# A change to a kernel

A Trainium2 kernel in Tile for eight cores. Each change is traced through the code before it is run; then its result is given, and at the end why.

## The inputs

From the reference program:

~~~python
D_MODEL = 2048
BATCH = 1
SEQ = 1024
DEPTH = 1
MIX_W = D_MODEL
ATT_W = MIX_W // 2
HEAD_DIM = 128
N_ATT_HEADS = ATT_W // HEAD_DIM
CONV_W = MIX_W // 4
CONV_TAPS = 3
POOL_W = MIX_W - ATT_W - CONV_W
POOL_WINDOWS = (2, 4, 8, 16)
POOL_GROUP = POOL_W // len(POOL_WINDOWS)
Q_BLOCK = 128
LN_EPS = 1e-5
DEEPNORM_ALPHA = (2 * DEPTH) ** 0.25
DEEPNORM_BETA = (8 * DEPTH) ** -0.25
IN_WIDTHS = (ATT_W, ATT_W, ATT_W, ATT_W, N_ATT_HEADS,
             CONV_W, CONV_W, CONV_W, CONV_W, POOL_W, POOL_W)
IN_W = sum(IN_WIDTHS)
IN_SPLITS = tuple(sum(IN_WIDTHS[:i + 1]) for i in range(len(IN_WIDTHS) - 1))
kernel_name = "hybrid_fox_shortconv_pool_deepnorm"
_drawn_inputs = setup_float32
def setup_float32(seed: int = 0) -> dict:
    key = jax.random.key(0)
    ks = jax.random.split(key, 10)
    x = jax.random.normal(ks[0], (BATCH, SEQ, D_MODEL), jnp.float32)
    w_in = jax.random.normal(ks[1], (DEPTH, D_MODEL, IN_W), jnp.float32) * D_MODEL ** -0.5
    b_f = jax.random.uniform(ks[2], (DEPTH, N_ATT_HEADS), jnp.float32, 1.0, 4.0)
    conv_w = jax.random.normal(ks[3], (DEPTH, CONV_TAPS, CONV_W), jnp.float32) * CONV_TAPS ** -0.5
    pool_w = jax.random.normal(ks[4], (DEPTH, len(POOL_WINDOWS), POOL_GROUP, POOL_GROUP),
                               jnp.float32) * POOL_GROUP ** -0.5
    pool_scale = 1.0 + 0.1 * jax.random.normal(ks[5], (DEPTH, POOL_W), jnp.float32)
    w_out = jax.random.normal(ks[6], (DEPTH, MIX_W, D_MODEL), jnp.float32) * (
        MIX_W ** -0.5 * DEEPNORM_BETA)
    ln_g = 1.0 + 0.1 * jax.random.normal(ks[7], (DEPTH, D_MODEL), jnp.float32)
    ln_b = 0.02 * jax.random.normal(ks[8], (DEPTH, D_MODEL), jnp.float32)
    return {"x": x, "w_in": w_in, "b_f": b_f, "conv_w": conv_w, "pool_w": pool_w,
            "pool_scale": pool_scale, "w_out": w_out, "ln_g": ln_g, "ln_b": ln_b}
def setup_float32(seed=0):
    import zlib
    import numpy as np
    out = dict(_drawn_inputs(seed))
    spreads = {}
    factors = {'pool_scale': 4.361, 'ln_b': 2.873}
    for name, (base, spread) in spreads.items():
        noise = np.random.default_rng([zlib.crc32(name.encode()), seed]).standard_normal(out[name].shape)
        drawn = base * np.exp(spread * noise) if base else spread * noise
        out[name] = __import__('jax').numpy.asarray(drawn.astype(out[name].dtype))
    for name, factor in factors.items():
        out[name] = (out[name] * factor).astype(out[name].dtype)
    return out
def setup_inputs():
    return {k: jnp.asarray(v).astype(jnp.bfloat16) for k, v in setup_float32(0).items()}
~~~

## The kernel

This version passes the check below. Lines that stand in the diff are not repeated here, as marked.

~~~python
import numpy as np
import ml_dtypes
import concourse.bass as bass
import concourse.tile as tile
from concourse import mybir
BF = mybir.dt.bfloat16
F32 = mybir.dt.float32
ALU = mybir.AluOpType
ACTF = mybir.ActivationFunctionType
ALPHA = 2.0 ** 0.25
SCALE = 128 ** -0.5
NEG = -1.0e30
def input_shard_spec():
    return {}
def _tables():
    bf = ml_dtypes.bfloat16
    idt = np.arange(128)
    ident = np.eye(128, dtype=np.float32)
    upper = (idt[:, None] <= idt[None, :]).astype(np.float32)
    cb = np.concatenate([ident, upper, np.ones((128, 128), np.float32)], 1).astype(bf)
    mask = np.where(idt[None, :] <= idt[:, None], 0.0, NEG).astype(np.float32)
    group = (idt[:, None] % 32 == idt[None, :] % 32).astype(np.float32) * 0.25
    cf = np.concatenate([mask, group], 1).astype(np.float32)
    band = np.zeros((8, 128, 3, 128), np.float32)
    tp = idt[:, None]
    t = idt[None, :]
    for r in range(8):
        w = (2, 4, 8, 16)[r // 2]
        inw = (tp <= t) & (tp > t - w)
        band[r, :, 0] = inw / np.minimum(t + 1, w) - (tp == t)
        band[r, :, 1] = inw / float(w) - (tp == t)
        band[r, :, 2] = ((tp - 128) > t - w) / float(w)
    return cb, cf, band.reshape(8, 128, 384).astype(bf)
def kernel(tc, ins, outs):
    nc = tc.nc
    x, w_in, w_out = ins["x"], ins["w_in"], ins["w_out"]
    out = outs[0]
    cb_np, cf_np, band_np = _tables()
    cb_d = nc.inline_tensor(cb_np, name="cb_tab")
    cf_d = nc.inline_tensor(cf_np, name="cf_tab")
    band_d = nc.inline_tensor(band_np, name="band_tab")
    nc.scalar.preload_act_table_set("natural_log_exp_and_others")
    ps = nc.sync.partition_id()
    pa = nc.scalar.partition_id()
    w3 = w_in[0].rearrange("(k p) n -> p k n", p=128)
    with (
        tc.sbuf_pool(name="over", bufs=1) as ovp,
        tc.tile_pool(name="dr", bufs=1, space=bass.MemoryType.DRAM) as drp,
        tc.sbuf_pool(name="const", bufs=1) as cpool,
# ... lines 50 to 115 stand in the diff
        nat = cpool.tile([128, 8, 192], BF, name="nat")
# ... lines 117 to 195 stand in the diff
                hi = wp.tile([128, 1], BF, name="hi")
                nc.vector.tensor_copy(hi[:], nl[:])
                hif = wp.tile([128, 1], F32, name="hif")
# ... lines 199 to 208 stand in the diff
                if b == 0:
# ... lines 210 to 247 stand in the diff
                tg = wp.tile([128, 256], F32, name="tg", bufs=1)
                silu_div(tg[64:128], ec[64:128], a2[64:128, 0:256])
                o = p * 256
                nc.vector.tensor_mul(uT[64:128, o + 2:o + 258], a2[0:64, 0:256], c1[0:64, :])
                nc.vector.tensor_mul(tg[64:128], tg[64:128], c1[64:128, :])
                yc = wp.tile([128, 256], F32, name="yc", bufs=1)
                nc.vector.tensor_scalar(yc[64:128], uT[64:128, o:o + 256], cwf[64:128, 0:1], None, ALU.mult)
# ... lines 255 to 264 stand in the diff
                    c1 = min(nk, c0 + 512)
                    nc.tensor.matmul(s_ps[:, c0:c1], lhsT=qT[:, b * 128:(b + 1) * 128], rhs=kT[:, c0:c1], start=True, stop=True)
                s_sb = wp.tile([128, 1024], F32, name="ssb")
                mx = wp.tile([128, 2], F32, name="mx")
                if b > 0:
                    nc.vector.tensor_tensor_reduce(s_sb[:, 0:b * 128], s_ps[:, 0:b * 128], ncb[:, 0:b * 128], 1.0, NEG,
                                                   ALU.add, ALU.max, mx[:, 0:1])
                nc.vector.tensor_tensor_reduce(s_sb[:, b * 128:nk], s_ps[:, b * 128:nk], ncds[b][:], 1.0,
                                               mx[:, 0:1] if b > 0 else NEG, ALU.add, ALU.max, mx[:, 1:2])
                nm = wp.tile([128, 1], F32, name="nm")
                nc.vector.tensor_scalar(nm[:], mx[:, 1:2], -1.0, None, ALU.mult)
                pr = wp.tile([128, 1024], BF, name="pr")
                rs = wp.tile([128, 1], F32, name="rs")
                nc.scalar.activation(pr[:, 0:nk], s_sb[:, 0:nk], ACTF.Exp, bias=nm[:], accum_out=rs[:])
                rr = wp.tile([128, 1], F32, name="rr")
# ... lines 280 to 313 stand in the diff
                nc.vector.bn_stats(st[:], zt[:])
# ... lines 315 to 321 stand in the diff
                nc.vector.tensor_add(gs[:, 1:2], gs[:, 1:2], gs[:, 2:3])
                nc.vector.tensor_mul(gs[:, 3:4], gs[:, 0:1], gs[:, 0:1])
                nc.vector.tensor_sub(gs[:, 1:2], gs[:, 1:2], gs[:, 3:4])
                rstd = wp.tile([128, 1], F32, name="rstd")
                nc.scalar.activation(rstd[:], gs[:, 1:2], ACTF.Ln, bias=epst[:])
# ... lines 327 to 349 stand in the diff
~~~

## The check

Each version is built for the chip and then run in the instruction-level simulator with its race detector on. The run must end, and the outputs must be finite and agree with the reference within bounds. A version can fail by a data race, a semaphore race, a deadlock, NaN or inf, wrong values, a read of memory that it has not written, or a refusal by the build. The simulator fills memory that was never written with NaN and refuses most reads of bytes that still belong to an earlier tile. Tile gives a tile its slot at its first write; tiles of one tag take their slots in the order in which the code first writes them, while other ready work may be reordered; a deadlock over slots is found when the kernel is built. The race detector takes semaphore waits and drains, with what follows from them, as order. Queue order serves between TensorE's matmuls and transposes, except in the row-tile case below; on another engine it does not order a compute instruction's write after an earlier compute instruction's read, whatever the distance. It also counts as data races, when nothing orders them, two engines on one PSUM bank and 32-partition quadrant, reads included; two matmuls from different row tiles of one tiling mode into one bank and quadrant; and two Pool instructions in which different Q7 cores both read or both write the same 16 partitions, the cores being counted from each operand's start partition. A wait on an engine's compute instruction covers its earlier compute instructions. Most reads of SBUF or PSUM bytes last written under another tensor's name are refused, padding included.

## Change 1, to the kernel above

~~~diff
--- before.py
+++ after.py
@@ -50,66 +50,65 @@
         tc.sbuf_pool(name="work", bufs=2) as wp,
         tc.psum_pool(name="ps", bufs=1) as pp,
     ):
-        xT = [ovp.tile([128, 8, 16, 32], BF, name=f"xT{p}", offset=p * 8192) for p in range(4)]
-        yr = [cpool.tile([128, 8, 2, 32], BF, name=f"yr{p}") for p in range(4)]
-        og = [drp.tile([256, 2048], BF, name=f"og{p}") for p in range(4)]
+        yrA = [cpool.tile([128, 8, 32], BF, name=f"yrA{p}") for p in range(4)]
+        yrB = [cpool.tile([128, 8, 32], BF, name=f"yrB{p}") for p in range(4)]
+        ysA = [cpool.tile([128, 8, 32], BF, name=f"ysA{p}") for p in range(4)]
+        ysB = [cpool.tile([128, 8, 32], BF, name=f"ysB{p}") for p in range(4)]
+        og = [drp.tile([256, 2048], BF, name=f"og{p}") for p in range(3)]
+        ogs = cpool.tile([128, 8, 512], BF, name="ogs")
         xn = [cpool.tile([128, 16, 256], BF, name=f"xn{p}") for p in range(4)]
-        xsrc = cpool.tile([128, 4, 16, 32], BF, name="xsrc")
-        ysrc = [cpool.tile([128, 8, 2, 32], BF, name=f"ysrc{p}") for p in range(4)]
         osrc = [cpool.tile([128, 512], BF, name=f"osrc{p}") for p in range(4)]
-        xs = cpool.tile([128, 2048], BF, name="xs")
-        for p in range(4):
-            (eng, pid) = ((nc.sync, ps), (nc.scalar, pa))[p % 2]
-            eng.dma_start(out=xs[p * 32:(p + 1) * 32, :], in_=x[0, bass.ds(pid * 32 + p * 256, 32), :])
+        xs = [ovp.tile([128, 2048], BF, name=f"xs{b}", offset=b * 4096) for b in range(8)]
+        wpu = ovp.tile([128, 16, 128], BF, name="wpu", offset=32768)
+        wpuT = ovp.tile([128, 16, 128], BF, name="wpuT", offset=32768 + 4096)
+        wo = [ovp.tile([128, 8, 2048], BF, name="wo0", offset=0), ovp.tile([128, 8, 2048], BF, name="wo1", offset=32768)]
         cb = cpool.tile([128, 384], BF, name="cb")
-        nc.sync.dma_start(out=cb[:], in_=cb_d[:, :])
-        ident, upper, ones = cb[:, 0:128], cb[:, 128:256], cb[:, 256:384]
-        wpu = cpool.tile([128, 16, 128], BF, name="wpu")
+        cf = cpool.tile([128, 256], F32, name="cf")
         wnat = cpool.tile([128, 16, 257], BF, name="wnat")
-        nc.scalar.dma_start(out=wpu[:], in_=w3[:, :, bass.ds((pa // 2) * 128 + 6152, 128)])
-        nc.sync.dma_start(out=wnat[:, :, 0:128], in_=w3[:, :, bass.ds(ps * 128 + 2048, 128)])
-        pw = cpool.tile([128, 64], BF, name="pw")
-        nc.scalar.dma_start(out=pw[:], in_=ins["pool_w"][0, bass.ds(pa // 2, 1), :, bass.ds((pa % 2) * 64, 64)].rearrange("g c d -> (g c) d"))
-        psc = cpool.tile([128, 64], BF, name="psc")
-        nc.scalar.dma_start(out=psc[:], in_=ins["pool_scale"][0:1, bass.ds(pa * 64, 64)].broadcast_to([128, 64]))
-        nc.sync.dma_start(out=wnat[:, :, 192:256], in_=w3[:, :, bass.ds(ps * 64 + 6664, 64)])
-        nc.sync.dma_start(out=wnat[:, :, 256:257], in_=w3[:, :, bass.ds(ps + 4096, 1)])
         wq = cpool.tile([128, 16, 128], BF, name="wq")
         wk = cpool.tile([128, 16, 128], BF, name="wk")
         wg = cpool.tile([128, 16, 128], BF, name="wg")
         wc1 = cpool.tile([128, 16, 128], BF, name="wc1")
         wc2 = cpool.tile([128, 16, 128], BF, name="wc2")
+        pw = cpool.tile([128, 64], BF, name="pw")
+        psc = cpool.tile([128, 64], BF, name="psc")
+        bf_t = cpool.tile([128, 1], BF, name="bf_t")
+        band = cpool.tile([128, 384], BF, name="band")
+        cw = cpool.tile([128, 3], BF, name="cw")
+        xres = cpool.tile([128, 4, 512], BF, name="xres")
+        gb = cpool.tile([128, 2, 512], BF, name="gb")
+        ident, upper, ones = cb[:, 0:128], cb[:, 128:256], cb[:, 256:384]
+        maskt, grp = cf[:, 0:128], cf[:, 128:256]
+        def ldx(eng, b):
+            eng.dma_start(out=xs[b][:], in_=x[0, b * 128:(b + 1) * 128, :])
+        nc.scalar.dma_start(out=cb[:], in_=cb_d[:, :])
+        ldx(nc.sync, 0)
+        ldx(nc.scalar, 1)
+        nc.sync.dma_start(out=wk[:], in_=w3[:, :, bass.ds(ps * 128 + 1024, 128)])
+        ldx(nc.scalar, 2)
+        ldx(nc.sync, 3)
         nc.scalar.dma_start(out=wq[:], in_=w3[:, :, bass.ds(pa * 128, 128)])
-        nc.sync.dma_start(out=wk[:], in_=w3[:, :, bass.ds(ps * 128 + 1024, 128)])
-        bf_t = cpool.tile([128, 1], BF, name="bf_t")
-        nc.scalar.dma_start(out=bf_t[:], in_=ins["b_f"][0:1, bass.ds(pa, 1)].broadcast_to([128, 1]))
-        cf = cpool.tile([128, 256], F32, name="cf")
-        nc.scalar.dma_start(out=cf[:], in_=cf_d[:, :])
-        maskt, grp = cf[:, 0:128], cf[:, 128:256]
-        nc.scalar.dma_start(out=wg[:], in_=w3[:, :, bass.ds(pa * 128 + 3072, 128)])
+        nc.sync.dma_start(out=wpu[:], in_=w3[:, :, bass.ds((ps // 2) * 128 + 6152, 128)])
+        nc.scalar.dma_start(out=pw[:], in_=ins["pool_w"][0, bass.ds(pa // 2, 1), :, bass.ds((pa % 2) * 64, 64)].rearrange("g c d -> (g c) d"))
+        nc.scalar.dma_start(out=psc[:], in_=ins["pool_scale"][0:1, bass.ds(pa * 64, 64)].broadcast_to([128, 64]))
+        nc.sync.dma_start(out=wnat[:, :, 0:128], in_=w3[:, :, bass.ds(ps * 128 + 2048, 128)])
+        nc.sync.dma_start(out=wnat[:, :, 192:256], in_=w3[:, :, bass.ds(ps * 64 + 6664, 64)])
+        nc.sync.dma_start(out=wnat[:, :, 256:257], in_=w3[:, :, bass.ds(ps + 4096, 1)])
+        nc.sync.dma_start(out=bf_t[:], in_=ins["b_f"][0:1, bass.ds(ps, 1)].broadcast_to([128, 1]))
+        nc.sync.dma_start(out=cf[:], in_=cf_d[:, :])
+        nc.sync.dma_start(out=band[:], in_=band_d[bass.ds(ps, 1), :, :].rearrange("r p c -> (r p) c"))
+        nc.sync.dma_start(out=wg[:], in_=w3[:, :, bass.ds(ps * 128 + 3072, 128)])
         nc.sync.dma_start(out=wc1[:, :, 0:64], in_=w3[:, :, bass.ds(ps * 64 + 4616, 64)])
         nc.sync.dma_start(out=wc1[:, :, 64:128], in_=w3[:, :, bass.ds(ps * 64 + 4104, 64)])
+        nc.sync.dma_start(out=cw[64:128, :], in_=ins["conv_w"][0, :, bass.ds(ps * 64, 64)].rearrange("j c -> c j"))
         nc.sync.dma_start(out=wc2[:, :, 0:64], in_=w3[:, :, bass.ds(ps * 64 + 5128, 64)])
         nc.sync.dma_start(out=wc2[:, :, 64:128], in_=w3[:, :, bass.ds(ps * 64 + 5640, 64)])
-        band = cpool.tile([128, 384], BF, name="band")
-        nc.sync.dma_start(out=band[:], in_=band_d[bass.ds(ps, 1), :, :].rearrange("r p c -> (r p) c"))
-        cw = cpool.tile([128, 3], BF, name="cw")
-        nc.sync.dma_start(out=cw[64:128, :], in_=ins["conv_w"][0, :, bass.ds(ps * 64, 64)].rearrange("j c -> c j"))
-        xres = cpool.tile([128, 4, 512], BF, name="xres")
-        xv = x[0].rearrange("(p ri) d -> ri p d", p=4)
-        gb = cpool.tile([128, 2, 512], BF, name="gb")
-        for j in range(4):
-            nc.sync.dma_start(out=xres[j * 32:(j + 1) * 32], in_=xv[bass.ds(ps * 32, 32), :, j * 512:(j + 1) * 512])
-            nc.sync.dma_start(out=gb[j * 32:(j + 1) * 32, 0, :], in_=ins["ln_g"][0:1, j * 512:(j + 1) * 512].broadcast_to([32, 512]))
-            nc.sync.dma_start(out=gb[j * 32:(j + 1) * 32, 1, :], in_=ins["ln_b"][0:1, j * 512:(j + 1) * 512].broadcast_to([32, 512]))
-        wo = [ovp.tile([128, 8, 2048], BF, name="wo0", offset=0), cpool.tile([128, 8, 2048], BF, name="wo1")]
+        for b in range(4, 8):
+            ldx(nc.sync, b)
         wo_att = w_out[0, 0:1024, :].rearrange("(r p) n -> p r n", p=128)
         wo_cv = w_out[0, 1024:1536, :].rearrange("(r p) n -> p r n", p=64)
         wo_pl = w_out[0, 1536:2048, :].rearrange("(r p) n -> p r n", p=64)
-        for q in range(4):
-            sl = slice(q * 2, q * 2 + 2)
-            nc.sync.dma_start(out=wo[1][0:64, sl], in_=wo_pl[:, sl])
-            nc.sync.dma_start(out=wo[1][64:128, sl], in_=wo_cv[:, sl])
+        xv = x[0].rearrange("(p ri) d -> ri p d", p=4)
         qT = cpool.tile([128, 1024], BF, name="qT")
         kT = cpool.tile([128, 1024], BF, name="kT")
         sgT = cpool.tile([128, 1024], BF, name="sgT")
@@ -117,79 +116,71 @@
         ncb = cpool.tile([128, 1024], F32, name="ncb")
         uT = cpool.tile([128, 1026], BF, name="uT")
         nc.vector.memset(uT[64:128, 0:2], 0.0)
-        cwf = cpool.tile([128, 3], F32, name="cwf")
-        nc.vector.tensor_copy(cwf[64:128, :], cw[64:128, :])
-        bfn = cpool.tile([128, 1], F32, name="bfn")
-        nc.vector.tensor_copy(bfn[:], bf_t[:])
         epst = cpool.tile([128, 1], F32, name="epst")
         nc.vector.memset(epst[:], 1e-5)
         onet = cpool.tile([128, 1], F32, name="onet")
         nc.vector.memset(onet[:], 1.0)
+        cwf = cpool.tile([128, 3], F32, name="cwf")
+        bfn = cpool.tile([128, 1], F32, name="bfn")
         with tc.collective(
             replica_groups=[list(range(8))],
-            shared_outs=[t[:] for t in xT + yr + og],
+            shared_outs=[t[:] for t in yrA + yrB + og] + [ogs[:]],
             sems=12,
         ) as cc:
-            def allgather(dst, src, slot):
-                return cc.remote_dma_broadcast_einops(dst, src, remote_sem=cc.sems[slot], repeat="R p c -> S p R c")
-            def alltoall(dst, src, slot):
-                return cc.remote_dma_broadcast_einops(dst, src, remote_sem=cc.sems[slot], rearrange="R p S c -> S p R c")
-            for h in range(2):
-                pt = pp.tile([128, 8, 128], BF, name=f"xtp{h}", tag="pp", bufs=2)
-                for k in range(8):
-                    nc.tensor.transpose(pt[:, k, :], xs[:, (h * 8 + k) * 128:(h * 8 + k + 1) * 128], ident)
-                dst = xsrc[:, :, h * 8:(h + 1) * 8, :].rearrange("c p k i -> c k p i")
-                src = pt[:].rearrange("c k (p i) -> c k p i", p=4)
-                if h == 0:
-                    nc.vector.tensor_copy(dst, src)
-                else:
-                    nc.scalar.copy(dst, src)
-            for p in range(4):
-                inc = allgather(xT[p][:].rearrange("c r k i -> c r (k i)"), xsrc[:, p].rearrange("c k i -> c (k i)"), p)
-                cc.wait_inc(cc.sems[p], inc, acquire=[xT[p][:]])
-            def relayout(p):
+            def tr(b):
+                p, hb = b // 2, b % 2
                 for h in range(2):
-                    ks = slice(h * 8, h * 8 + 8)
-                    nc.vector.tensor_copy(xn[p][:, ks, :].rearrange("c k (r i) -> c k r i", r=8),
-                                          xT[p][:, :, ks, :].rearrange("c r k i -> c k r i"))
-            pws = cpool.tile([128, 64], BF, name="pws")
-            nc.vector.tensor_mul(pws[:], pw[:], psc[:])
-            wpuT = cpool.tile([128, 16, 128], BF, name="wpuT")
-            for h in range(2):
-                pt = pp.tile([128, 8, 128], BF, name=f"wpt{h}", tag="pp", bufs=2)
-                for k in range(8):
-                    nc.tensor.transpose(pt[:, k, :], wpu[:, h * 8 + k, :], ident)
-                if h == 0:
-                    nc.vector.tensor_copy(wpuT[:, 0:8], pt[:])
-                else:
-                    nc.scalar.copy(wpuT[:, 8:16], pt[:])
-            for h in range(2):
-                pw_ps = pp.tile([128, 8, 64], F32, name=f"pwps{h}", tag="pp", bufs=2)
-                for k in range(8):
-                    nc.tensor.matmul(pw_ps[:, k, :], lhsT=wpuT[:, h * 8 + k, :], rhs=pws[:], start=True, stop=True)
-                nc.vector.tensor_copy(wnat[:, h * 8:(h + 1) * 8, 128:192], pw_ps[:])
+                    pt = pp.tile([128, 8, 128], BF, name=f"xtp{b}_{h}", tag="pp", bufs=3)
+                    for k in range(8):
+                        nc.tensor.transpose(pt[:, k, :], xs[b][:, (h * 8 + k) * 128:(h * 8 + k + 1) * 128], ident)
+                    dst = xn[p][:, h * 8:(h + 1) * 8, hb * 128:(hb + 1) * 128]
+                    if h == 0:
+                        nc.vector.tensor_copy(dst, pt[:])
+                    else:
+                        nc.scalar.copy(dst, pt[:])
+            def fold():
+                pws = cpool.tile([128, 64], BF, name="pws")
+                nc.vector.tensor_mul(pws[:], pw[:], psc[:])
+                for h in range(2):
+                    pt = pp.tile([128, 8, 128], BF, name=f"wpt{h}", tag="pp", bufs=3)
+                    for k in range(8):
+                        nc.tensor.transpose(pt[:, k, :], wpu[:, h * 8 + k, :], ident)
+                    if h == 0:
+                        nc.vector.tensor_copy(wpuT[:, 0:8], pt[:])
+                    else:
+                        nc.scalar.copy(wpuT[:, 8:16], pt[:])
+                for h in range(2):
+                    pw_ps = pp.tile([128, 8, 64], F32, name=f"pwps{h}", tag="pp", bufs=3)
+                    for k in range(8):
+                        nc.tensor.matmul(pw_ps[:, k, :], lhsT=wpuT[:, h * 8 + k, :], rhs=pws[:], start=True, stop=True)
+                    if h == 0:
+                        nc.vector.tensor_copy(wnat[:, h * 8:(h + 1) * 8, 128:192], pw_ps[:])
+                    else:
+                        nc.scalar.copy(wnat[:, h * 8:(h + 1) * 8, 128:192], pw_ps[:])
+                nc.vector.tensor_copy(bfn[:], bf_t[:])
             def silu_div(dst, e, g):
                 nc.vector.tensor_scalar(e, e, 1.0, None, ALU.add)
                 nc.vector.reciprocal(e, e)
                 nc.vector.tensor_mul(dst, g, e)
-            ncds = {}
-            def nat_proj(b):
+            ncds, sgps, uhs, yps = {}, {}, {}, {}
+            def nat_mm(b):
                 p, hb = b // 2, b % 2
-                acc = pp.tile([128, 512], F32, name=f"nat{b}", tag="pp", bufs=2)
+                acc = pp.tile([128, 512], F32, name=f"nat{b}", tag="pp", bufs=3)
                 for k in range(16):
                     nc.tensor.matmul(acc[:, 0:257], lhsT=xn[p][:, k, hb * 128:hb * 128 + 128], rhs=wnat[:, k, :],
                                      start=(k == 0), stop=(k == 15))
-                nc.scalar.copy(nat[:, b, :], acc[:, 0:192])
-                eg = wp.tile([128, 64], F32, name="eg")
-                nc.scalar.activation(eg[:], acc[:, 192:256], ACTF.Exp, scale=-1.0)
-                sgp = wp.tile([128, 64], F32, name="sgp")
-                silu_div(sgp[:], eg[:], acc[:, 192:256])
                 z = wp.tile([128, 1], F32, name="z")
                 nc.vector.tensor_add(z[:], acc[:, 256:257], bfn[:])
                 za = wp.tile([128, 1], F32, name="za")
                 nc.vector.scalar_tensor_tensor(za[:], z[:], -1.0, z[:], ALU.mult, ALU.min)
                 nc.scalar.activation(za[:], za[:], ACTF.Exp)
                 nc.scalar.activation(za[:], za[:], ACTF.Ln, bias=onet[:])
+                eg = wp.tile([128, 64], F32, name="eg")
+                nc.scalar.activation(eg[:], acc[:, 192:256], ACTF.Exp, scale=-1.0)
+                nc.scalar.copy(nat[:, b, :], acc[:, 0:192])
+                sgp = wp.tile([128, 64], F32, name="sgp", bufs=3)
+                silu_div(sgp[:], eg[:], acc[:, 192:256])
+                sgps[b] = sgp
                 nl = wp.tile([128, 1], F32, name="nl")
                 nc.vector.tensor_scalar(nl[:], z[:], -1.0, 0.0, ALU.mult, ALU.max)
                 nc.vector.tensor_add(nl[:], nl[:], za[:])
@@ -199,10 +190,13 @@
                 nc.vector.tensor_copy(hif[:], hi[:])
                 lo = wp.tile([128, 1], F32, name="lo")
                 nc.vector.tensor_sub(lo[:], nl[:], hif[:])
-                uh = wp.tile([128, 2, 128], BF, name="uh")
+                uh = wp.tile([128, 2, 128], BF, name="uh", bufs=3)
                 nc.vector.tensor_scalar(uh[:, 0], upper, hif[:], None, ALU.mult)
                 nc.vector.tensor_scalar(uh[:, 1], upper, lo[:], None, ALU.mult)
-                cps = pp.tile([128, 512], F32, name=f"cps{b}", tag="sm", bufs=1)
+                uhs[b] = uh
+            def nat_p0(b):
+                uh = uhs[b]
+                cps = pp.tile([128, 512], F32, name=f"cps{b}", tag="sm", bufs=2)
                 nc.tensor.matmul(cps[:, 0:128], lhsT=ones, rhs=uh[:, 0], start=True, stop=False)
                 nc.tensor.matmul(cps[:, 0:128], lhsT=ones, rhs=uh[:, 1], start=False, stop=True)
                 sl = slice(b * 128, (b + 1) * 128)
@@ -210,38 +204,46 @@
                     nc.vector.tensor_copy(ncb[:, sl], cps[:, 0:128])
                 else:
                     nc.vector.tensor_scalar(ncb[:, sl], cps[:, 0:128], ncb[:, b * 128 - 1:b * 128], None, ALU.add)
-                ncd = wp.tile([128, 128], F32, name="ncd")
+                ncd = wp.tile([128, 128], F32, name="ncd", bufs=4)
                 nc.vector.tensor_add(ncd[:], ncb[:, sl], maskt)
                 ncds[b] = ncd
-                zp = pp.tile([128, 512], F32, name=f"zp{b}", tag="sm", bufs=1)
+                zp = pp.tile([128, 512], F32, name=f"zp{b}", tag="sm", bufs=2)
                 bd = band[:, 0:128] if b == 0 else band[:, 128:256]
                 nc.tensor.matmul(zp[:, 0:64], lhsT=bd, rhs=nat[:, b, 128:192], start=True, stop=(b == 0))
                 if b > 0:
                     nc.tensor.matmul(zp[:, 0:64], lhsT=band[:, 256:384], rhs=nat[:, b - 1, 128:192], start=False, stop=True)
-                yp = wp.tile([128, 64], BF, name="yp")
-                nc.vector.tensor_mul(yp[:], zp[:, 0:64], sgp[:])
-                ypt = pp.tile([128, 1024], BF, name=f"ypt{b}", tag="sm", bufs=1)
-                nc.tensor.transpose(ypt[0:64, 0:128], yp[:], ident)
-                nc.vector.tensor_copy(ysrc[p][0:64, hb * 4:hb * 4 + 4, 1, :], ypt[0:64, 0:128].rearrange("c (s i) -> c s i", s=4))
+                yp = wp.tile([128, 64], BF, name="yp", bufs=3)
+                nc.vector.tensor_mul(yp[:], zp[:, 0:64], sgps[b][:])
+                yps[b] = yp
+            def nat_p1(b):
+                p, hb = b // 2, b % 2
+                ypt = pp.tile([128, 1024], BF, name=f"ypt{b}", tag="sm", bufs=2)
+                nc.tensor.transpose(ypt[0:64, 0:128], yps[b][:], ident)
+                nc.scalar.copy(ysB[p][0:64, hb * 4:hb * 4 + 4, :], ypt[0:64, 0:128].rearrange("c (s i) -> c s i", s=4))
             def tproj(p, w, name):
-                acc = pp.tile([128, 512], F32, name=f"{name}{p}", tag="pp", bufs=2)
+                acc = pp.tile([128, 512], F32, name=f"{name}{p}", tag="pp", bufs=3)
                 for k in range(16):
                     nc.tensor.matmul(acc[:, 0:256], lhsT=w[:, k, :], rhs=xn[p][:, k, :], start=(k == 0), stop=(k == 15))
                 return acc
-            def proj_qk(p):
-                sl = slice(p * 256, (p + 1) * 256)
+            def pk(p):
                 acc = tproj(p, wk, "k")
-                nc.scalar.copy(kT[:, sl], acc[:, 0:256])
+                nc.scalar.copy(kT[:, p * 256:(p + 1) * 256], acc[:, 0:256])
+            def pq(p):
                 acc = tproj(p, wq, "q")
-                nc.scalar.mul(qT[:, sl], acc[:, 0:256], SCALE)
+                nc.scalar.mul(qT[:, p * 256:(p + 1) * 256], acc[:, 0:256], SCALE)
+            def pg(p):
                 acc = tproj(p, wg, "g")
                 e = wp.tile([128, 256], F32, name="ega")
                 nc.scalar.activation(e[:], acc[:, 0:256], ACTF.Exp, scale=-1.0)
-                silu_div(sgT[:, sl], e[:], acc[:, 0:256])
-            def proj_rest(p):
+                silu_div(sgT[:, p * 256:(p + 1) * 256], e[:], acc[:, 0:256])
+            c1s = {}
+            def pc1(p):
                 a1 = tproj(p, wc1, "c1")
-                c1 = wp.tile([128, 256], F32, name="c1s", bufs=1)
+                c1 = wp.tile([128, 256], F32, name="c1s", bufs=2)
                 nc.scalar.copy(c1[:], a1[:, 0:256])
+                c1s[p] = c1
+            def pc2(p):
+                c1 = c1s[p]
                 a2 = tproj(p, wc2, "c2")
                 ec = wp.tile([128, 256], F32, name="ec", bufs=1)
                 nc.scalar.activation(ec[64:128], a2[64:128, 0:256], ACTF.Exp, scale=-1.0)
@@ -255,10 +257,10 @@
                 for j in (1, 2):
                     nc.vector.scalar_tensor_tensor(yc[64:128], uT[64:128, o + j:o + j + 256], cwf[64:128, j:j + 1], yc[64:128],
                                                    ALU.mult, ALU.add)
-                nc.vector.tensor_mul(ysrc[p][64:128, :, 1, :], yc[64:128].rearrange("c (s i) -> c s i", s=8),
+                nc.vector.tensor_mul(ysB[p][64:128, :, :], yc[64:128].rearrange("c (s i) -> c s i", s=8),
                                      tg[64:128].rearrange("c (s i) -> c s i", s=8))
-            def attn(b):
-                p, hb = b // 2, b % 2
+            prs, dgs, pTs = {}, {}, {}
+            def a1(b):
                 nk = (b + 1) * 128
                 s_ps = pp.tile([128, 1024], F32, name=f"s{b}", tag="s", bufs=1)
                 for c0 in range(0, nk, 512):
@@ -280,34 +282,50 @@
                 nc.vector.reciprocal(rr[:], rs[:])
                 dg = wp.tile([128, 128], BF, name="dg")
                 nc.vector.tensor_scalar(dg[:], ident, rr[:], None, ALU.mult)
+                prs[b], dgs[b] = pr, dg
+            def a2(b):
+                pr, dg = prs[b], dgs[b]
                 pT = wp.tile([128, 8, 128], BF, name="pT")
                 for g0 in range(0, b + 1, 4):
                     g1 = min(b + 1, g0 + 4)
-                    t_ps = pp.tile([128, 4, 128], F32, name=f"pt{b}_{g0}", tag="pt", bufs=2)
+                    t_ps = pp.tile([128, 4, 128], F32, name=f"pt{b}_{g0}", tag="pt", bufs=1)
                     for j in range(g0, g1):
                         nc.tensor.matmul(t_ps[:, j - g0, :], lhsT=pr[:, j * 128:(j + 1) * 128], rhs=dg[:], start=True, stop=True)
                     if g0 == 0:
                         nc.vector.tensor_copy(pT[:, g0:g1], t_ps[:, 0:g1 - g0])
                     else:
                         nc.scalar.copy(pT[:, g0:g1], t_ps[:, 0:g1 - g0])
-                yv = pp.tile([128, 512], F32, name=f"yv{b}", tag="sm", bufs=1)
+                pTs[b] = pT
+            def a3(b):
+                p, hb = b // 2, b % 2
+                pT = pTs[b]
+                yv = pp.tile([128, 512], F32, name=f"yv{b}", tag="sm", bufs=2)
                 for j in range(b + 1):
                     nc.tensor.matmul(yv[:, 0:128], lhsT=nat[:, j, 0:128], rhs=pT[:, j, :], start=(j == 0), stop=(j == b))
-                nc.vector.tensor_mul(ysrc[p][:, hb * 4:hb * 4 + 4, 0, :], yv[:, 0:128].rearrange("c (s i) -> c s i", s=4),
+                nc.vector.tensor_mul(ysA[p][:, hb * 4:hb * 4 + 4, :], yv[:, 0:128].rearrange("c (s i) -> c s i", s=4),
                                      sgT[:, b * 128:(b + 1) * 128].rearrange("c (s i) -> c s i", s=4))
-            def send_y(p):
-                inc = alltoall(yr[p][:].rearrange("c r a i -> c r (a i)"), ysrc[p][:].rearrange("c s a i -> c s (a i)"), 4 + p)
-                cc.wait_inc(cc.sems[4 + p], inc, acquire=[yr[p][:]])
-            def out_proj(p):
-                acc = pp.tile([128, 512], F32, name=f"op{p}", tag="op", bufs=1)
-                n = 0
-                for a in (1, 0):
-                    for r in range(8):
-                        for j in range(4):
-                            nc.tensor.matmul(acc[j * 32:(j + 1) * 32, :], lhsT=yr[p][:, r, a, :],
-                                             rhs=wo[a][:, r, j * 512:(j + 1) * 512],
-                                             start=(n == 0), stop=(n == 15), tile_position=(0, j * 32))
-                        n += 1
+            incs = {}
+            def send(dst, src, slot):
+                incs[slot] = cc.remote_dma_broadcast_einops(dst[:], src[:], remote_sem=cc.sems[slot], rearrange="R p S c -> S p R c")
+            def sB(p):
+                send(yrB[p], ysB[p], 4 + p)
+            def sA(p):
+                send(yrA[p], ysA[p], p)
+            accs = {}
+            def opm(p, a):
+                yr = (yrA, yrB)[a][p]
+                slot = a * 4 + p
+                cc.wait_inc(cc.sems[slot], incs[slot], acquire=[yr[:]])
+                if a == 1:
+                    accs[p] = pp.tile([128, 512], F32, name=f"op{p}", tag="pp", bufs=3)
+                acc = accs[p]
+                for r in range(8):
+                    for j in range(4):
+                        nc.tensor.matmul(acc[j * 32:(j + 1) * 32, :], lhsT=yr[:, r, :],
+                                         rhs=wo[a][:, r, j * 512:(j + 1) * 512],
+                                         start=(a == 1 and r == 0), stop=(a == 0 and r == 7), tile_position=(0, j * 32))
+            def ln(p):
+                acc = accs[p]
                 zt = wp.tile([128, 512], F32, name="zt")
                 nc.vector.scalar_tensor_tensor(zt[:], xres[:, p, :], ALPHA, acc[:], ALU.mult, ALU.add)
                 st = wp.tile([128, 6], F32, name="st")
@@ -315,7 +333,7 @@
                 mv = wp.tile([128, 3], F32, name="mv")
                 nc.vector.bn_aggr(mv[:, 0:2], st[:])
                 nc.vector.tensor_mul(mv[:, 2:3], mv[:, 0:1], mv[:, 0:1])
-                gp = pp.tile([128, 512], F32, name=f"gp{p}", tag="sm", bufs=1)
+                gp = pp.tile([128, 512], F32, name=f"gp{p}", tag="sm", bufs=2)
                 nc.tensor.matmul(gp[:, 0:3], lhsT=grp, rhs=mv[:], start=True, stop=True)
                 gs = wp.tile([128, 4], F32, name="gs")
                 nc.vector.tensor_copy(gs[:, 0:3], gp[:, 0:3])
@@ -327,23 +345,57 @@
                 nc.scalar.activation(rstd[:], rstd[:], ACTF.Exp, scale=-0.5)
                 nc.vector.scalar_tensor_tensor(zt[:], zt[:], gs[:, 0:1], gb[:, 0, :], ALU.subtract, ALU.mult)
                 nc.vector.scalar_tensor_tensor(osrc[p][:], zt[:], rstd[:], gb[:, 1, :], ALU.mult, ALU.add)
-                inc = cc.remote_dma_broadcast_einops(og[p][:], osrc[p][:], remote_sem=cc.sems[8 + p],
-                                                     repeat="R (j i) c -> S (R i) (j c)", sizes=dict(j=4))
-                cc.wait_inc(cc.sems[8 + p], inc, acquire=[og[p][:]])
-                nc.sync.dma_start(out=out[0, p * 256:(p + 1) * 256, :], in_=og[p][:])
-            for p in range(4):
-                relayout(p)
-            for q in range(4):
-                sl = slice(q * 2, q * 2 + 2)
-                nc.sync.dma_start(out=wo[0][:, sl], in_=wo_att[:, sl])
-            for p in range(4):
-                nat_proj(2 * p)
-                nat_proj(2 * p + 1)
-                proj_qk(p)
-                attn(2 * p)
-                attn(2 * p + 1)
-                proj_rest(p)
-                send_y(p)
-                if p > 0:
-                    out_proj(p - 1)
-            out_proj(3)
+                if p < 3:
+                    incs[8 + p] = cc.remote_dma_broadcast_einops(og[p][:], osrc[p][:], remote_sem=cc.sems[8 + p],
+                                                         repeat="R (j i) c -> S (R i) (j c)", sizes=dict(j=4))
+                else:
+                    incs[8 + p] = cc.remote_dma_broadcast_einops(ogs[:], osrc[p][:], remote_sem=cc.sems[8 + p],
+                                                         repeat="R p c -> S p R c")
+            def store(p):
+                dst = og[p][:] if p < 3 else ogs[:]
+                cc.wait_inc(cc.sems[8 + p], incs[8 + p], acquire=[dst])
+                if p < 3:
+                    nc.sync.dma_start(out=out[0, p * 256:(p + 1) * 256, :], in_=dst)
+                else:
+                    for j in range(4):
+                        (nc.sync, nc.scalar)[j % 2].dma_start(
+                            out=out[0, p * 256:(p + 1) * 256, j * 512:(j + 1) * 512].rearrange("(r i) c -> i r c", i=32),
+                            in_=ogs[j * 32:(j + 1) * 32])
+            def late_loads():
+                nc.vector.tensor_copy(cwf[64:128, :], cw[64:128, :])
+                for q in range(4):
+                    sl = slice(q * 2, q * 2 + 2)
+                    nc.sync.dma_start(out=wo[1][0:64, sl], in_=wo_pl[:, sl])
+                    nc.sync.dma_start(out=wo[1][64:128, sl], in_=wo_cv[:, sl])
+                for q in range(4):
+                    sl = slice(q * 2, q * 2 + 2)
+                    nc.sync.dma_start(out=wo[0][:, sl], in_=wo_att[:, sl])
+                for j in range(4):
+                    nc.sync.dma_start(out=xres[j * 32:(j + 1) * 32], in_=xv[bass.ds(ps * 32, 32), :, j * 512:(j + 1) * 512])
+                    nc.sync.dma_start(out=gb[j * 32:(j + 1) * 32, 0, :], in_=ins["ln_g"][0:1, j * 512:(j + 1) * 512].broadcast_to([32, 512]))
+                    nc.sync.dma_start(out=gb[j * 32:(j + 1) * 32, 1, :], in_=ins["ln_b"][0:1, j * 512:(j + 1) * 512].broadcast_to([32, 512]))
+            tr(0); tr(1); pk(0); tr(2); tr(3); pk(1); pq(0); pq(1)
+            fold()
+            nat_mm(0); nat_mm(1); nat_p0(0); nat_mm(2); nat_p0(1); nat_p1(0); nat_mm(3)
+            pg(0); a1(0); nat_p0(2); nat_p1(1)
+            pg(1); a2(0); a1(1); nat_p0(3); nat_p1(2)
+            pc1(0); a3(0); a2(1); a1(2); nat_p1(3)
+            pc2(0); a3(1); sB(0); sA(0); a2(2); a1(3)
+            tr(4); tr(5)
+            pc1(1); a3(2); a2(3)
+            tr(6); tr(7)
+            late_loads()
+            pc2(1); a3(3); sB(1); sA(1)
+            pk(2); pq(2); nat_mm(4); nat_mm(5); nat_p0(4); pg(2); a1(4); nat_p0(5); nat_p1(4)
+            pc1(2); a2(4); a1(5); nat_p1(5)
+            pc2(2); a3(4); a2(5)
+            opm(0, 1); a3(5); sB(2); sA(2); opm(0, 0); ln(0)
+            pk(3); pq(3); nat_mm(6); nat_mm(7); nat_p0(6); pg(3); a1(6); nat_p0(7); nat_p1(6)
+            store(0)
+            pc1(3); a2(6); a1(7); nat_p1(7)
+            pc2(3); a3(6); sB(3)
+            opm(1, 1); a2(7)
+            opm(1, 0); a3(7); sA(3); ln(1)
+            opm(2, 1); opm(2, 0); ln(2)
+            opm(3, 1); opm(3, 0); ln(3)
+            store(1); store(2); store(3)
~~~

### Trace

1. The diff, hunk by hunk.
- Hunk 1 removes `xT`, `xsrc` and the single `xs`. It adds `yrA/yrB/ysA/ysB` and `ogs`, puts `xs[0..7]`, `wpu`, `wpuT` and both `wo` tiles at fixed offsets in `ovp`, and reorders the loads.
- Hunk 2 removes the writes of `cwf` and `bfn` at their declarations and the x allgather. It adds `tr(b)` and `fold()`, raises tag "pp" to bufs=3, and splits `nat_proj` into `nat_mm`, `nat_p0` and `nat_p1`.
- Hunk 3 gives `uh` three buffers and "sm" two.
- Hunk 4 gives `ncd` four buffers and `yp` three. It splits the projections into `pk/pq/pg/pc1/pc2`; `c1s` gets two buffers.
- Hunk 5 sends the conv output to `ysB` and opens `a1`.
- Hunk 6 splits attention into `a1/a2/a3`, sets "pt" to bufs=1, and adds `send`, `opm` and `ln`, with the output accumulator in "pp".
- Hunk 7 gives `gp` two "sm" buffers.
- Hunk 8 adds the split final send, `store`, `late_loads` and a new hand-written schedule.

2. Do the PSUM banks fit? "pp" tiles are at most 2048 bytes (8x128 bf16, 8x64 fp32, 512 fp32), so 3 banks. "sm" takes 2, "s" is 4096 bytes and takes 2, "pt" takes 1. The sum is 8, which is the 8 banks of 2 KiB the Trainium skill gives under PSUM. It fits.

3. SBUF: `ovp` grows by 32768 bytes per partition while `wo1` leaves `cpool` with 32768. `xsrc`, `xs`, `wpu` and `wpuT` leave with 16384; `ogs` adds 8192. `yrA/yrB/ysA/ysB` total 4x4x512 = 8192, equal to the old `yr` plus `ysrc`. Work buffers grow by about 3 KiB. The total falls.

4. Overlays. `xs[b]` covers b*4096 up to 32768, the same bytes as `wo0`. `wpu` and `wpuT` cover 32768 to 40960, inside `wo1`. Could a `wo` load land before the last read of what lies beneath? `late_loads()` is called after `tr(6); tr(7)` and after `fold()`, so every reader of `xs`, `wpu` and `wpuT` comes earlier in the code, and the release dependencies of Tile order the loads after them. The first reads of `wo` are in `opm(0, 1)`, after `late_loads()`.

5. Is the x layout preserved? `tr(b)` puts `xs[b]` columns (h*8+k)*128 transposed into `xn[p][:, h*8+k, hb*128:...]`. Token p*256 + hb*128 + i lands at free index hb*128 + i. The old route placed r*32+i, the same order. For b=0, 3 and 7 the targets are xn[0] low half, xn[1] high half and xn[3] high half.

6. Rotating work buffers. `sgp` and `uh` (bufs=3): the order is nat_mm 0, 1, p0(0), nat_mm 2, p0(1), nat_mm 3, so at the fourth write slot 0 has already been read by `nat_p0(0)`. `ncd` (bufs=4): the fifth is written in `nat_p0(4)`, after `a1(0)` read the first. `pT` (bufs=2): `a2(2)` writes after `a3(0)` and, in code, after `a3(1)`. `pr` and `dg` are consumed by `a2(b)` before `a1(b+2)`. No slot cycle appears here.

7. "pp" with the output accumulator: `opm(1, 1)` opens `op1` and `ln(1)` closes it; between them come only `a2(7)`, `opm(1, 0)`, `a3(7)` and `sA(3)`, none of which uses "pp". The same is true of p=0. Three slots suffice.

8. The moved names need their writers. `bfn` is written at the end of `fold()`, which stands before `nat_mm(0)`, its first reader; `bf_t` is loaded earlier. `wnat[:, :, 128:192]` is written by both halves of `fold()`; the other columns come by DMA. `pws` and `wpuT` are written inside `fold()` before their matmuls.

9. `cwf`: the old line `nc.vector.tensor_copy(cwf[64:128, :], cw[64:128, :])` followed its declaration. After the change only `cwf = cpool.tile([128, 3], F32, name="cwf")` remains there, and the copy sits as the first line of `late_loads()`. The reader is `pc2`: `nc.vector.tensor_scalar(yc[64:128], uT[64:128, o:o + 256], cwf[64:128, 0:1], None, ALU.mult)`, then `cwf[64:128, j:j + 1]` for j = 1, 2. Is the first call of `pc2` after `late_loads()`?

10. Running the schedule: `pc1(0); a3(0); ...`, then `pc2(0); a3(1); sB(0); sA(0); a2(2); a1(3)`, then `tr(4); tr(5)`, `pc1(1); a3(2); a2(3)`, `tr(6); tr(7)`, then `late_loads()`, then `pc2(1)`. So `pc2(0)` comes a full five lines before the only write of `cwf`. Could reordering save it? Dependencies follow the order of accesses in the code, so the copy is a write after that read and is not a producer for it. No other line writes `cwf`; the elided lines all stand in the diff. `pc2(0)` therefore reads three fp32 columns on partitions 64 to 127 that nothing has written. `pc2(1)` to `pc2(3)` see the copy.

11. How does it show? `cwf` has no slot yet, since a slot comes with the first write, so the read is of a tile with no contents: either the unwritten read is reported as such, or the simulator's NaN would flow through `yc` into `ysB[0]` and the outputs. The unwritten read is met first.

12. Remaining places. `ysB[0]` is otherwise complete before `sB(0)`: `nat_p1(0)` and `nat_p1(1)` fill partitions 0 to 63, `pc2(0)` fills 64 to 127. `ysA[0]` has `a3(0)` and `a3(1)`. Semaphore slots are p, 4+p and 8+p, all 12 distinct, each with one wait. The `opm` matmuls begin with `start` at a==1, r==0 in each of four quadrants (partitions j*32), so no clear crosses another column tile.

13. `ogs` receives `R p c -> S p R c`, and `store(3)` reads 32 partitions x 8 x 512 into rows (r i), columns j*512, matching the reshaped output.

14. Weighing: the sole fault found is the read of `cwf` in `pc2(0)`, certain on every schedule because the write follows it in the code. The forecast is failure by a read of memory never written, with a builder complaint or NaN as less likely forms of the same fault.

Verdict before the run: it reads memory that it has not written, or goes out of bounds (chance of passing: 4 in 100).

### Result

The version read memory that it had not written, or went out of bounds.

~~~text
concourse.bass_interp.WorkerFailure: Worker process crashed during simulation: 1 (exit code 1), 2 (exit code 1), 3 (exit code 1), 4 (exit code 1), 5 (exit code 1), 6 (exit code 1), 7 (exit code 1), 8 (exit code 1)
Worker 1 raised RuntimeError: Attempt to read data for sbuf tensor cwf_205 (id: 66) accessed memory that's uninitialized
(The other workers' errors are in this exception's `raised`, and on stderr.)
~~~

## Trying a fix

Steps 9 to 11 found this fault: the message's `cwf_205` (id 66), uninitialized on worker 1, is the `cwf` that `pc2(0)` reads. The copy from `cw` must precede that call; moving only this line leaves the overlaid `wo` loads in place.

~~~diff
--- before.py
+++ after.py
@@ -363,5 +363,4 @@
                             in_=ogs[j * 32:(j + 1) * 32])
             def late_loads():
-                nc.vector.tensor_copy(cwf[64:128, :], cw[64:128, :])
                 for q in range(4):
                     sl = slice(q * 2, q * 2 + 2)
@@ -381,4 +380,5 @@
             pg(1); a2(0); a1(1); nat_p0(3); nat_p1(2)
             pc1(0); a3(0); a2(1); a1(2); nat_p1(3)
+            nc.vector.tensor_copy(cwf[64:128, :], cw[64:128, :])
             pc2(0); a3(1); sB(0); sA(0); a2(2); a1(3)
             tr(4); tr(5)
~~~

The copy now stands before every call of `pc2`, after the load of `cw`, and writes exactly partitions 64 to 127 and the three columns that are read. It adds no tile, slot or space, and `cw` is loaded before the `wo` loads, so no wait can close a cycle. The remaining risk is a second fault later in the run, in the overlays, the split sends or the new store, that the early stop hid; the buffer order printed shows none. Chance of passing: 87 in 100.

The patched version passed the check.

The run confirms that the placement of one copy was the whole fault for this checker; the patched version was not run on a chip. The patch cures the fault: all four `pc2` calls now follow the write. Nothing else in the change is given up, and the late `wo` loads stay. The end of `fold()`, beside the `bfn` copy, would serve as well.

## Why change 1 failed

The deciding rule is that a read takes its value from an earlier write in program order; a later write can only be made to wait for that read. It comes from the order of accesses in the code, and the message bears it out. In the passing kernel the copy followed the declaration of `cwf`, after the `cw` load and before any projection.

No chip run is shown. If nothing there refuses the read, leftover SBUF bytes would serve as convolution taps for the first 256 tokens.

The trace in hindsight. Steps 9 and 10 decided it, and both hold on the deciding point.

Step 1 credits hunk 2 with the whole split of `nat_proj`; `nat_p0` begins in hunk 3 and `nat_p1` in hunk 4, which does not touch the verdict. Step 10 miscounts: "a full five lines before the only write". From the `pc2(0)` line, `tr(4); tr(5)`, the `pc1(1)` line, `tr(6); tr(7)` and `late_loads()` follow, so it is four. Step 11 rests its forecast on "`cwf` has no slot yet"; the message speaks only of uninitialized memory, for which the missing earlier write is enough.

The result confirms step 11's choice: the unwritten read is reported itself, in simulation, before any NaN travels. The patched version passed with the same overlays, rotations and PSUM tiles, so the checker found no fault in them. Space and bank sums recount correctly.

To carry over. When a change moves an initialising write or its readers, find the first read in call order rather than definition order, and check that the write comes before it.
